# A change to a kernel

A Trainium2 kernel in raw Bass. Each change is traced through the code before it is run; then its result is given, and at the end why.

## The inputs

From the reference program:

~~~python
D_MODEL = 1024
BATCH = 1
SEQ = 512
DEPTH = 1
N_MEM = 256
D_MIX = D_MODEL
D_HYENA = D_MIX // 2
HYENA_GROUPS = 8
HYENA_ORDER = 2
D_MLSTM = D_MIX - D_HYENA
MLSTM_HEADS = 4
MLSTM_HEAD_DIM = D_MLSTM // MLSTM_HEADS
MLSTM_CHUNK = 64
FILTER_BANDS = 16
FILTER_EMB = 1 + 2 * FILTER_BANDS
FILTER_HIDDEN = 64
FILTER_DIRS = 2
FILTER_CH = HYENA_ORDER * FILTER_DIRS * D_HYENA
FILTER_OUT_SCALE = 0.05
DECAY_TARGET = 1e-2
SHORT_DECAY_PCT = 0.3
LONG_DECAY_PCT = 1.5
XATTN_HEADS = 4
XATTN_HEAD_DIM = D_MODEL // XATTN_HEADS
D_FF = 4 * D_MODEL
EPS = 1e-6
HY_COLS = (HYENA_ORDER + 1) * D_HYENA
ML_QK_COLS = 2 * D_MLSTM
ML_GATE_COLS = 4 * MLSTM_HEADS
D_IN_PROJ = HY_COLS + ML_QK_COLS + 2 * D_MLSTM + ML_GATE_COLS
DEPTH_2 = 2
CONV_WIDTH = 512
CONV_K = 3
SWA_HEADS = 8
SWA_KV_HEADS = 2
SWA_HEAD_DIM = 64
WINDOW = 128
SWA_BLOCK = 128
GLA_HEADS = 4
GLA_DK = 64
GLA_DV = 128
GLA_GATE_RANK = 16
GLA_GATE_TAU = 16.0
GLA_CHUNK = 64
MLA_HEADS = 4
MLA_Q_RANK = 256
MLA_NOPE = 64
def setup_inputs(seed=0):
    out = dict(first_inputs(seed))
    for name, value in second_inputs(seed + 1).items():
        if name != "x":
            out[name + "_2"] = value
    return out
def setup_inputs(seed=0):
    import zlib
    import numpy as np
    out = dict(_drawn_inputs(seed))
    spreads = {}
    factors = {'hy_filt_freq1': 8.0,
     'hy_filt_freq2': 8.0,
     'hy_norm_g': 4.785,
     'ml_conv_b': 5.215,
     'ml_norm_g': 4.918,
     'norm_x_g': 8.0,
     'norm_mem_g': 8.0,
     'norm_ff_g': 3.277,
     'ev_sinks_2': 8.0,
     'od_gla_b_gate_2': 7.186,
     'od_gla_norm_g_2': 8.0,
     'od_mla_q_norm_g_2': 8.0,
     'od_mla_kv_norm_g_2': 8.0}
    for name, (base, spread) in spreads.items():
        noise = np.random.default_rng([zlib.crc32(name.encode()), seed]).standard_normal(out[name].shape)
        drawn = base * np.exp(spread * noise) if base else spread * noise
        out[name] = jnp.asarray(drawn.astype(out[name].dtype))
    for name, factor in factors.items():
        out[name] = (out[name] * factor).astype(out[name].dtype)
    return out
~~~

## The kernel

This version passes the check below. Parts that the changes do not touch are left out, as marked.

~~~python
import math
from contextlib import ExitStack
import numpy as _np
import concourse.bass as bass
from concourse import mybir
P = 128
T = 512
D = 1024
KT = D // P
HALF = T // 2
HALVES = slice(0, HALF), slice(HALF, T)
N_MEM = 256
# ... lines 13 to 26 left out
for _name, _n in ([(n, 8) for n in ("norm_mix", "norm_x", "norm_mem", "norm_ff", "final", "mix_g0", "mix_g1", "mix_b0",
# ... lines 28 to 56 left out
    def bank(self, key):
        return self.banks[self.at[key] % len(self.banks)]
# ... lines 59 to 69 left out
def build(nc, x_in, mem_in, weights, params, small_w, const, dft, y_out):
    with ExitStack() as ctx:
# ... lines 72 to 81 left out
        A = Ring(psum_a, sem("a_done"), [sem(f"a_free{i}") for i in range(4)])
        B = Ring(psum_b, sem("b_done"), [sem(f"b_free{i}") for i in range(3)])
        G = Ring(psum_b + [psum_den], sem("g_done"), [sem(f"g_free{i}") for i in range(4)])
        X = sb("X", KT, T)
        U = sb("U", KT, T)
        MIX = sb("MIX", KT, T)
# ... lines 88 to 163 left out
        QX = m.take(8, T)
# ... lines 165 to 193 left out
        PTM = m.take(4, 1280)
        STM = m.take(2, 5, 8)
# ... lines 196 to 201 left out
        VML = m.take(4, T)
# ... lines 203 to 206 left out
        CQ, CKV, KR = VML[:, 0:2, :], VML[:, 2:3, :], VML[:, 3:4, :]
# ... lines 208 to 212 left out
        AT = MIX[:, :, :].rearrange("p a b -> p (a b)")
# ... lines 214 to 217 left out
        PTM_AT = (0, 128, 384, 768)
# ... lines 219 to 225 left out
        class Rows:
            def __init__(self, name, heads, stride, blocks, width, scale, prob, stat, mask, trans, ring=B):
                self.name, self.heads, self.stride, self.blocks = name, heads, stride, blocks
                self.width, self.scale, self.prob, self.stat, self.mask = width, scale, prob, stat, mask
                self.per_bank = 512 // stride
                self.banks = heads // self.per_bank
                self.trans, self.ring = trans, ring
            def view(self, b, h0, n):
                if self.prob is AT:
                    w = self.width(b)
                    return AT[:, PM_AT[b]:PM_AT[b] + 4 * w].rearrange("p (h w) -> p h w", w=w)[:, h0:h0 + n, :]
                return self.prob[:, b % 2, :].rearrange("p (h w) -> p h w", w=self.stride)[:, h0:h0 + n, 0:self.width(b)]
        def groups(b, heads, n):
            every = [(h, k) for h in range(heads) for k in range(n)]
            return [every[i:i + 4] for i in range(0, len(every), 4)]
        def by_key(blocks, n):
            return [[(i, k) for i in range(blocks)] for k in range(n)]
        XA = Rows("xa", 4, 256, 4, lambda h: 256, 256 ** -0.5, PX, STX, None, lambda h: by_key(4, 2))
        SWA = Rows("swa", 8, 256, 4, lambda b: 256 if b else 128, 64 ** -0.5, PES, STE, "band",
                   lambda b: groups(b, 8, 2 if b else 1), G)
        MLA = Rows("mla", 4, 512, 4, lambda b: 128 * (b + 1), 96 ** -0.5, AT, STM, "causal_add",
                   lambda b: groups(b, 4, b + 1) if b < 2 else [[(h, k) for k in range(b + 1)] for h in range(4)], G)
        def filter_ring(o, tt, d):
            return B if o and 2 * tt + d < 3 else A
        class Mlp:
            def __init__(self, name, groups, gated, norm, next_norm):
                self.name, self.groups, self.gated, self.norm, self.next_norm = name, groups, gated, norm, next_norm
                self.ups = ("gate", "up") if gated else ("up",)
                self.head = (("gate", 0), ("up", 0)) if gated else (("up", 0), ("up", 1))
                self.later_ups = [(what, j) for j in range(groups) for what in self.ups if (what, j) not in self.head]
                chunks = [(c, range(4 * c, 4 * c + 4)) for c in range(groups // 2)]
                both = [("both", range(2 * groups - 2, 2 * groups))] if groups % 2 else []
                self.low_steps = [(("low", c), tiles) for c, tiles in chunks] + both
                self.high_steps = both + [(("high", c), tiles) for c, tiles in chunks]
                self.down_panels = [key for key, _ in self.low_steps] + [key for key, _ in self.high_steps[len(both):]]
        FF = Mlp("ff", FF_GROUPS, False, "ff", "final")
        GLU0 = Mlp("glu0", GLU_GROUPS, True, "ln_mix0", "ln_ffn0")
        GLU1 = Mlp("glu1", GLU_GROUPS, True, "ln_mix1", "ln_ffn1")
        NORMS = ("mix", "mem", "x", "ff", "final", "ln_mix0", "ln_ffn0", "ln_mix1", "ln_ffn1")
        NORMS_LN = NORMS[5:]
        n_pieces = lambda name: 1 if name == "mem" else 2
        piece_no = {n: sum(n_pieces(m) for m in NORMS[:i]) for i, n in enumerate(NORMS)}
        PIECES = [(name, half) for name in NORMS for half in range(n_pieces(name))]
        PAIRED = ("mix", "x", "ff", "final")
        SUMMED = {"x": "out", "ff": "xo", "final": FF, "ln_mix0": "eo", "ln_ffn0": GLU0, "ln_mix1": "oo", "ln_ffn1": GLU1}
        HEAD = {"ff": ("ff", "up", 0), "final": "ea", "ln_mix0": ("glu0", "gate", 0), "ln_ffn0": "gqk", "ln_mix1": ("glu1", "gate", 0)}
# ... lines 272 to 278 stand in the diff
                return (source.name, "y", kt) if kt < 4 else (source.name, "z", half, (kt - 4) // 2)
            key = (source, kt, half)
            return key if key in A.at else (source, kt)
        block = ctx.enter_context(nc.Block())
        @block.tensor
        def _(pe):
            def reuse(R, key):
                bank = R.take(key)
                if R.uses_before(key):
                    pe.wait_ge(R.freed_sem(key), R.uses_before(key))
                return bank
            regular = [0]
            def panel(home=None):
                g = len(released)
                if home is None:
                    home = regular[0] % 2
                    regular[0] += 1
                pe.wait_ge(sem("panel_low"), g + 1)
                home_of.append(home)
                earlier.append(last_in.get(home))
                last_in[home] = g
                released.append(None)
                return HOMES[home], g
            def product(out, left, right, first, last):
                nc.tensor.matmul(out, left(0), right(0), start=first, stop=False)
                nc.tensor.matmul(out, left(0), right(1), start=False, stop=False)
                return nc.tensor.matmul(out, left(1), right(0), start=False, stop=last)
            def project_panel(name, q, rhs, width=T, first_wait=None, inside=None, after=None, home=None):
                w, g = panel(home)
                panel_of[name, q] = g
                w = w.rearrange("p l (k c) -> p l k c", k=KT)
                for pair in (((0, 1),) if first_wait else ((0,), (1,))):
                    banks = {m: reuse(A, (name, 2 * q + m)) for m in pair}
                    for kt in range(KT):
                        if first_wait:
                            first_wait(kt)
                        for m in pair:
                            last = product(banks[m][:, 0:width], lambda l: w[:, l, kt, m * P:(m + 1) * P],
                                           lambda l: rhs[:, l, kt, 0:width], kt == 0, kt == KT - 1)
                            if kt == KT - 1:
                                last.then_inc(A.done, 1)
                        if inside and kt == KT // 2 - 1:
                            inside(pair[0])
                    if after:
                        after(pair[0])
                released[g] = A.done, A.n
            def rows_panel(name, q, src, row_tiles, after=None):
# ... lines 326 to 328 left out
                for tt in range(row_tiles):
# ... lines 330 to 334 left out
                    if after:
                        after(tt)
                released[g] = A.done, A.n
            def half_panels(names, keys, homes, rhs, wait=None, inside=None, after=None, between=None):
                ws = []
                for half in range(2):
                    for n in range(2):
# ... lines 342 to 346 left out
                        for pair in (((0, 1),) if wait and n == 0 else ((0,), (1,))):
                            banks = {m: reuse(A, keys[n](m, half)) for m in pair}
                            for kt in range(KT):
# ... lines 350 to 356 left out
                                if inside and half + n == 0 and kt == KT // 2 - 1:
                                    inside()
                            if between and half:
                                between(2 * n + pair[0])
                        if after and half == 0:
                            after(n)
# ... lines 363 to 391 left out
                        tile_list[name].extend(((name, 2 * q + m), 2 * q + m, slice(0, T), q if m else None) for m in pair)
                    released[g] = A.done, A.n
                    q += 1
                if middle:
                    middle()
                if tail:
                    halves(q, homes=(None, IN_LAST) if tail in HEAD else None, between=sums_between(tail))
            def project_rows(name, panels, src, row_tiles):
                for q in range(panels):
                    w, g = panel()
                    panel_of.setdefault(name, g)
                    w = w.rearrange("p l (k c) -> p l k c", k=KT)
                    for tt in range(row_tiles):
                        bank = reuse(A, (name, q, tt))
                        for kt in range(KT):
                            last = product(bank[:, 0:PANEL_COLS], lambda l: src[:, l, kt, tt * P:(tt + 1) * P],
                                           lambda l: w[:, l, kt, :], kt == 0, kt == KT - 1)
                        last.then_inc(A.done, 1)
                    released[g] = A.done, A.n
            def norm_sum(name, half):
                bank = reuse(B, ("sum", name, half))
                n = piece_no[name] + half
                step = 2 if name in PAIRED else 1
                for kt in range(0, KT, step):
                    if name in PAIRED:
                        pe.wait_ge(sem("pair_summed"), 4 * (2 * PAIRED.index(name) + half) + kt // 2 + 1)
                    else:
                        pe.wait_ge(sem("squared"), 8 * n + kt + 1)
                    last = nc.tensor.matmul(bank[:, 0:HALF], ones, square_tile(kt), start=kt == 0, stop=kt == KT - step)
                last.then_inc(B.done, 1)
            def mean_sum(name, half):
                bank = reuse(B, ("mean", name, half))
                pe.wait_ge(sem("x_summed"), 2 * NORMS_LN.index(name) + half + 1)
                nc.tensor.matmul(bank[:, 0:HALF], ones, ROOT[:, HALVES[half]], start=True, stop=False)
                for kt in (KT - 2, KT - 1):
                    key = x_tile(name, kt, half)
                    pe.wait_ge(A.freed_sem(key), A.freed_at(key))
                    last = nc.tensor.matmul(bank[:, 0:HALF], ones, X[:, kt, HALVES[half]], start=False, stop=kt == KT - 1)
                last.then_inc(B.done, 1)
            def sums_between(name):
                def run(n):
                    if name in NORMS_LN and n == 0:
                        mean_sum(name, 0)
                    if n == sum_tile(name):
                        norm_sum(name, 0)
                return run
# ... lines 438 to 444 stand in the diff
                        pe.wait_ge(sem(f"low_{name}"), 8 * half + kt + 1)
                    else:
                        pe.wait_ge(sem(f"low_{name}" if kt % 2 else f"even_low_{name}"), 4 * half + kt // 2 + 1)
                return wait
            def low_whole(name):
                return lambda kt: pe.wait_ge(sem(f"low_{name}"), 8 * (n_pieces(name) - 1) + kt + 1)
            def keep_busy(n):
                data = ones_wide.bitcast(F16)[:, 0:T]
                for _ in range(n):
                    nc.tensor.matmul(psum_den[:, :], data[:, 0:P], data, start=True, stop=True)
            pe.wait_ge(sem("ones_set"), 1)
            keep_busy(10)
            norm_sum("mix", 0)
            keep_busy(32)
            first_in, first_banks = [], {}
            for half in range(2):
                for n, name in enumerate(("gate", ("in", 6))):
                    if half == 0:
                        w, g = panel()
                        panel_of[name] = g
                        first_in.append((w.rearrange("p l (k c) -> p l k c", k=KT), g))
                        for m in range(1 + n):
                            first_banks[n, m] = reuse(A, "gate" if n == 0 else ("in", 12 + m))
                    w, g = first_in[n]
                    for kt in range(KT):
                        if n == 0:
                            pe.wait_ge(sem(f"low_mix{half}"), kt + 1)
                        for m in range(1 + n):
                            last = product(first_banks[n, m][:, HALVES[half]], lambda l: w[:, l, kt, m * P:(m + 1) * P],
                                           lambda l: U16[:, l, kt, HALVES[half]], kt == 0, kt == KT - 1)
                            if half and kt == KT - 1:
                                last.then_inc(A.done, 1)
                    if half + n == 0:
                        norm_sum("mix", 1)
                    released[g] = A.done, A.n
            in_panel = []
            def in_tile(j, home=None):
                if j % 2 == 0:
                    w, g = panel(home)
                    panel_of["in", j // 2] = g
                    in_panel[:] = w.rearrange("p l (k c) -> p l k c", k=KT), g
                w, g = in_panel
                bank = reuse(A, ("in", j))
                for kt in range(KT):
                    last = product(bank[:, :], lambda l: w[:, l, kt, (j % 2) * P:(j % 2 + 1) * P], lambda l: U16[:, l, kt, :], kt == 0, kt == KT - 1)
                last.then_inc(A.done, 1)
# ... lines 491 to 549 left out
            def ml_turns(heads):
                for h in heads:
# ... lines 552 to 556 left out
            def head_sums(name, heads, sq, sel, R=B):
                bank = reuse(R, ("ss", name))
                for h in range(heads):
                    pe.wait_ge(sem(f"{name}_squared"), h + 1)
                    last = nc.tensor.matmul(bank[0:64, :], sel(h), sq(h), start=h == 0, stop=h == heads - 1)
                last.then_inc(R.done, 1)
            def head_roots(name, heads, rows, back, R=A):
                pe.wait_ge(sem(f"{name}_inverse"), 1)
                for h in heads:
# ... lines 566 to 613 left out
            for o in range(2):
# ... lines 615 to 627 left out
                if o:
                    norm_sum("mem", 0)
# ... lines 630 to 674 left out
            def row_program(R, score, meanwhile=None):
# ... lines 676 to 679 left out
                for b in range(R.blocks):
                    if b + 2 < R.blocks:
                        row_scores(R, b + 2, score)
                    row_turns(R, b)
                key = (R.name, "t", R.blocks - 1, len(R.trans(R.blocks - 1)) - 1)
                pe.wait_ge(B.freed_sem(key), B.freed_at(key))
            project_panel("km", 0, MEM16, N_MEM, first_wait=low_whole("mem"), home=IN_ARENA[0])
            norm_sum("x", 1)
# ... lines 688 to 844 left out
            project_panel("ev", 1, U16, after=lambda m: row_turns(SWA, 2) if m == 0 else None)
# ... lines 846 to 905 left out
                            pe.wait_ge(A.freed_sem(("gv", q, tt)), A.freed_at(("gv", q, tt)))
                for hh in range(2):
                    h = 2 * t + hh
                    bank = reuse(A, ("go", h))
                    for b in range(4):
                        at = AT[:, at_base(hh, 2 * b):at_base(hh, 2 * b) + P * (b + 1)].rearrange("p (i c) -> p i c", i=2)
                        out = bank[:, b * P:(b + 1) * P].rearrange("p (i c) -> p i c", i=2)
                        for st in range(b + 1):
                            last = nc.tensor.matmul(out, GV[:, st, h * P:(h + 1) * P], at[:, :, st * 64:(st + 1) * 64],
                                                    start=st == 0, stop=st == b)
                    last.then_inc(A.done, 1)
            for key in list(B.at)[-3:]:
                pe.wait_ge(B.freed_sem(key), B.freed_at(key))
            def gv0_after(tt):
                if tt == 1:
                    gla_scores(0)
                    gla_scores(1)
                elif tt == 2:
                    lat_sum()
                    gla_scores(2)
                elif tt == 3:
                    gla_scores(3)
            def gv1_after(tt):
                if tt == 2:
                    lat_roots()
                gla_scores(4 + tt)
            rows_panel("gv", 0, U16, 4, gv0_after)
            rows_panel("gv", 1, U16, 4, gv1_after)
            def gr0_after(m):
                if m == 0:
                    gla_outputs(0)
                gla_scores(8 + m)
            project_panel("gr", 0, U16, after=gr0_after)
            w, g = panel()
            panel_of["mla"] = g
            pe.wait_ge(sem("lat_low"), 3)
            uq = w[:, :, 0:1024].rearrange("p l (k c) -> p l k c", k=2)
            for h in range(4):
                bank = reuse(A, ("mq", h))
                for kt in range(2):
                    last = product(bank[:, :], lambda l: uq[:, l, kt, h * P:(h + 1) * P], lambda l: LAT16[:, l, kt, :], kt == 0, kt == 1)
                last.then_inc(A.done, 1)
                gla_scores(10 + h)
            for h in range(4):
                bank = reuse(A, ("mk", h))
                product(bank[0:64, :], lambda l: w[:, l, 1024 + 64 * h:1088 + 64 * h], lambda l: LAT16[:, l, 2, :], True, True).then_inc(A.done, 1)
# ... lines 952 to 964 stand in the diff
                for n in range(len(MLA.trans(b))):
                    key = ("mla", "t", b, n)
                    pe.wait_ge(G.freed_sem(key), G.freed_at(key))
            def gr1_after(m):
                if m:
                    return
                gla_scores(15)
                for tt in range(4):
                    bank = reuse(A, ("mv", tt))
                    product(bank[:, :], lambda l: LAT16[:, l, 2, tt * P:(tt + 1) * P], lambda l: w[:, l, 1280:1792], True, True).then_inc(A.done, 1)
                released[g] = A.done, A.n
                pe.wait_ge(sem("mla_q_ready"), 4)
                pe.wait_ge(sem("mla_kr_ready"), 4)
                for h in range(4):
                    pe.wait_ge(A.freed_sem(("mk", h)), A.freed_at(("mk", h)))
                row_scores(MLA, 0, score_mla)
                gla_outputs(1)
                row_scores(MLA, 1, score_mla)
                row_turns(MLA, 0)
                row_scores(MLA, 2, score_mla)
                head_sums("gla", 4, lambda h: KS[:, h, :], one_row, G)
                row_turns(MLA, 1)
                row_scores(MLA, 3, score_mla)
            project_panel("gr", 1, U16, after=gr1_after)
            head_roots("gla", range(3), RINV[0:64, :], row_back)
            row_turns(MLA, 2)
            head_roots("gla", (3,), RINV[0:64, :], row_back)
            for tt in range(4):
# ... lines 993 to 1002 stand in the diff
                    tail="ln_mix1")
            mlp(GLU1)
            mean_sum("ln_ffn1", 1)
            norm_sum("ln_ffn1", 1)
        def when_free(eng, R, key):
            eng.wait_ge(R.freed_sem(key), R.freed_at(key))
        def when_done(eng, R, key):
            eng.wait_ge(R.done, R.done_at(key))
        BIAS = {"ln_mix0": "mix_b0", "ln_ffn0": "ffn_b0", "ln_mix1": "mix_b1", "ln_ffn1": "ffn_b1"}
        GAIN = {"ln_mix0": "mix_g0", "ln_ffn0": "ffn_g0", "ln_mix1": "mix_g1", "ln_ffn1": "ffn_g1"}
        in_qk = lambda kt, half: QK[:, kt, HALVES[half]]
        in_qx = lambda kt, half: QX[:, kt, HALVES[half]]
        in_nt = lambda kt, half: NT[:, kt, HALVES[half]]
        in_x = lambda kt, half: X[:, kt, HALVES[half]]
        in_mem = lambda kt, half: MEM[:, kt, :]
        @block.scalar
        def _(act):
            steps = [0]
            def link(ins):
                steps[0] += 1
                ins.then_inc(sem("act_step"), 1)
                act.wait_ge(sem("act_step"), steps[0])
            def squares(name, half, src, ready=None):
                n = piece_no[name] + half
                if n:
                    when_done(act, B, ("sum",) + PIECES[n - 1])
                for kt in range(KT):
                    if ready:
                        ready(kt)
                    nc.scalar.activation(square_tile(kt), src(kt, half), ACT.Square).then_inc(sem("squared"), 1)
            def root_table():
                nc.scalar.activation(TABLE[:, :], EPS[:, 0:1], ACT.Sqrt)
            def root(name, half, eps=0):
                key = ("sum", name, half)
                when_done(act, B, key)
                nc.scalar.activation(ROOT[:, HALVES[half]], B.bank(key)[:, 0:HALF], ACT.Sqrt, bias=EPS[:, eps:eps + 1], scale=1.0 / D)\
                    .then_inc(B.freed_sem(key), 1)
            def split(g):
                act.wait_ge(landed[g % 2], 16 * (g // 2 + 1))
                if earlier[g] is not None:
                    act.wait_ge(*released[earlier[g]])
                nc.scalar.activation(HOMES[home_of[g]][:, 0, :], W[g % 2][:, :], ACT.Copy, scale=W_SCALE).then_inc(sem("panel_high"), 1)
            def used(name, n=0):
                split(panel_of[name] + n + 2)
            def high(ready, n, out, src, signal, bias=None):
                act.wait_ge(ready, n)
# ... lines 1049 to 1070 left out
            def row_exps(R, b):
# ... lines 1072 to 1075 left out
                for h in range(R.heads):
# ... lines 1077 to 1079 left out
            def row_copies(R, b):
                for n, grp in enumerate(R.trans(b)):
                    key = (R.name, "t", b, n)
                    when_done(act, R.ring, key)
                    bank = R.ring.bank(key)
                    h0, k0 = grp[0]
                    cols = slice(b * P, (b + 1) * P)
                    whole = bank[:, :].rearrange("p (s c) -> p s c", s=4)
                    if R is XA:
                        last = nc.scalar.activation(PTX[:, 2 * b + n, :], bank[:, :], ACT.Copy)
                    elif R is SWA and b:
                        last = nc.scalar.activation(PTE[:, 2 * h0:2 * h0 + 4, cols], whole, ACT.Copy)
                    elif R is SWA:
                        last = nc.scalar.activation(PTE[:, 2 * h0 + 1:2 * h0 + 8:2, cols], whole, ACT.Copy)
                    else:
                        w = R.width(b)
                        heads = len(grp) * P // w
                        last = nc.scalar.activation(PTM[:, h0:h0 + heads, PTM_AT[b]:PTM_AT[b] + w],
                                                    bank[:, 0:heads * w].rearrange("p (h w) -> p h w", w=w), ACT.Copy)
                    last.then_inc(R.ring.freed_sem(key), 1)
            def row_program(R, meanwhile=None):
                row_exps(R, 0)
                for b in range(R.blocks):
                    if b + 1 < R.blocks:
                        row_exps(R, b + 1)
                    row_copies(R, b)
# ... lines 1106 to 1142 left out
            def layer_norm(name, meanwhile=None):
                n = NORMS_LN.index(name)
                root_table()
                for half in range(2):
                    squares(name, half, in_x, lambda kt: act.wait_ge(sem("centred"), 16 * n + 8 * half + kt + 1))
# ... lines 1148 to 1150 left out
                    for kt in range(KT):
                        x, bias = in_x(kt, half), par(BIAS[name], kt)
# ... lines 1153 to 1164 left out
            squares("mix", 0, in_x, lambda kt: act.wait_ge(sem(f"x_landed0_{kt // 2}"), 16))
# ... lines 1166 to 1171 left out
            squares("mix", 1, in_x)
# ... lines 1173 to 1271 left out
            def ml_high(heads):
                for h in heads:
# ... lines 1274 to 1314 left out
            squares("x", 0, in_x, lambda kt: when_free(act, A, x_tile("x", kt, 0)))
            split(panel_of["out"] + 5)
            root("x", 0)
            for kt in range(KT):
                high_tile("x", 0, kt, in_qx, U16)
# ... lines 1320 to 1345 left out
            squares("x", 1, in_x, lambda kt: when_free(act, A, x_tile("x", kt, 1)))
# ... lines 1347 to 1350 left out
            for kt in range(KT):
                high_tile("x", 1, kt, in_qx, U16)
# ... lines 1353 to 1363 left out
            row_copies(XA, 0)
# ... lines 1365 to 1367 left out
            row_copies(XA, 1)
# ... lines 1369 to 1371 left out
            row_copies(XA, 2)
            ox_high(1)
            vm_copy(3)
            row_copies(XA, 3)
# ... lines 1376 to 1387 left out
            norm("ff", in_x, in_nt, U16, lambda: first_tiles(FF, 0, 0))
            mlp(FF)
            norm("final", in_x, in_x, U16, lambda: copy_tiles("ea", lambda j: EV[:, EA[j], :], tile_list["ea"][:2]))
# ... lines 1391 to 1409 left out
            row_copies(SWA, 0)
# ... lines 1411 to 1413 left out
            row_copies(SWA, 1)
            used(("ev", 5))
            row_exps(SWA, 3)
            row_copies(SWA, 2)
            ev_copy(1)
            row_copies(SWA, 3)
# ... lines 1420 to 1485 left out
            when_done(act, G, "lat_ss")
            nc.scalar.activation(ROOT[0:64, :], G.bank("lat_ss")[0:64, :], ACT.Sqrt, bias=EPS[0:64, 0:1]).then_inc(G.freed_sem("lat_ss"), 1)
            gv_copy(0, 3)
            gla_exps(5)
            gv_copy(1, 0)
            gla_exps(6)
            used(("gv", 0))
            gv_copy(1, 1)
            gla_exps(7)
            gv_copy(1, 2)
            gla_exps(8)
            for n in range(3):
                key = ("lat", n // 2)
                high(A.freed_sem(key), A.freed_at(key), LAT16[:, 0, n, :], CQN[:, n, :], "lat_high")
            gv_copy(1, 3)
            gla_exps(9)
            used(("gv", 1))
            go_copy(0)
            go_copy(1)
            gla_exps(10)
            gr_copy(0)
            gr_copy(1)
            gla_exps(11)
            used(("gr", 0))
            for idx in range(12, 16):
                gla_exps(idx)
            for h in range(4):
                copy_out(A, ("mk", h), KML[0:64, h, :], A.bank(("mk", h))[0:64, :], scale=DESCALE)
            gr_copy(2)
            act.wait_ge(sem("mla_kr_ready"), 4)
            for tt in range(4):
                copy_out(A, ("mv", tt), VML[:, tt, :], A.bank(("mv", tt))[:, :], scale=DESCALE)
            used("mla")
            row_exps(MLA, 0)
            go_copy(2)
            go_copy(3)
            for h in range(4):
                when_free(act, A, ("go", h))
                nc.scalar.activation(KS[:, h, :], OGL[:, h, :], ACT.Square).then_inc(sem("gla_squared"), 1)
            row_exps(MLA, 1)
            row_copies(MLA, 0)
            root_rows("gla", ROOT[0:64, :], P, G)
            row_exps(MLA, 2)
            row_copies(MLA, 1)
            row_exps(MLA, 3)
# ... lines 1531 to 1539 stand in the diff
            used("oo", 1)
            for n in range(2):
                split(head_panel("ln_mix1", n))
            layer_norm("ln_mix1", lambda: first_tiles(GLU1, 0, 0))
            mlp(GLU1)
            layer_norm("ln_ffn1")
        @block.vector
        def _(dve):
            steps = [0]
            def link(ins):
                steps[0] += 1
                ins.then_inc(sem("dve_step"), 1)
                dve.wait_ge(sem("dve_step"), steps[0])
            def inverse(name, half):
                when_free(dve, B, ("sum", name, half))
                link(nc.vector.reciprocal(RINV[:, HALVES[half]], ROOT[:, HALVES[half]]))
            def split(g):
                home = HOMES[home_of[g]]
                dve.wait_ge(sem("panel_high"), g + 1)
                nc.vector.scalar_tensor_tensor(out=home[:, 1, :], in0=W[g % 2][:, :], scalar=W_SCALE, in1=home[:, 0, :],
                                               op0=ALU.mult, op1=ALU.subtract).then_inc(sem("panel_low"), 1)
            def used(name, n=0):
                split(panel_of[name] + n + 2)
            def used_all(name, panels):
                for q in range(panels):
                    used(name, q)
            def low(ready, n, out, src, high_part, signal):
                dve.wait_ge(sem(ready), n)
                nc.vector.tensor_tensor(out, src, high_part, ALU.subtract).then_inc(sem(signal), 1)
            def gain_tiles(name, half, src, out, gain, late={}):
                here = name in BIAS and name != "ln_ffn1"
                for kt in range(KT):
                    nc.vector.scalar_tensor_tensor(out=out(kt, half), in0=src(kt, half), scalar=par(gain, kt), in1=RINV[:, HALVES[half]],
                                                   op0=ALU.mult, op1=ALU.mult).then_inc(sem(f"gained_{name}"), 1)
                    if here and kt % 2:
                        x = out(kt - 1, half)
                        dve.wait_ge(sem(f"high_{name}"), 8 * half + kt)
                        nc.vector.scalar_tensor_tensor(out=U16[:, 1, kt - 1, HALVES[half]], in0=x, scalar=par(BIAS[name], kt - 1),
                                                       in1=U16[:, 0, kt - 1, HALVES[half]], op0=ALU.add, op1=ALU.subtract)\
                            .then_inc(sem(f"even_low_{name}"), 1)
                    if kt in late:
                        late[kt]()
            late_at = {"ff": (1, 3, 5), "final": (1, 4), "ln_mix0": (1, 5), "ln_mix1": (1, 5), "ln_ffn0": (4,), "ln_ffn1": (6,)}
            def norm(name, src, out, gain):
                first, second = arrivals(name)
                at = sum_tile(name) + 1
# ... lines 1586 to 1589 left out
                for half in range(2):
                    if name in NORMS_LN:
                        centre(name, half)
                    if half == 0:
                        for add in second[:at]:
                            add()
                    inverse(name, half)
                    assert half or len(late_at[name]) == len(second) - at
                    late = dict(zip(late_at[name], second[at:])) if half == 0 else {}
                    gain_tiles(name, half, src, out, gain, late)
# ... lines 1600 to 1652 left out
            def row_max(R, b):
# ... lines 1654 to 1674 left out
                link(nc.vector.tensor_reduce(st[:, 0, 0:R.heads], R.view(b, 0, R.heads), AX, ALU.max))
# ... lines 1676 to 1678 left out
                nc.vector.tensor_scalar(st[:, 1, 0:R.heads], st[:, 0, 0:R.heads], -1.0, None, ALU.mult).then_inc(sem(f"{R.name}_max"), 1)
            def row_norm(R, b):
# ... lines 1681 to 1684 left out
                link(nc.vector.reciprocal(st[:, 0, 0:R.heads], st[:, 2, 0:R.heads]))
                for h in range(R.heads):
# ... lines 1687 to 1689 left out
            def row_program(R, meanwhile=()):
                row_max(R, 0)
                for b in range(R.blocks):
                    if b + 1 < R.blocks:
# ... lines 1694 to 1750 left out
            def layer_norm(name):
                norm(name, in_x, in_x, GAIN[name])
# ... lines 1753 to 1755 left out
            for half in range(2):
                inverse("mix", half)
                gain_tiles("mix", half, in_x, in_qk, "norm_mix")
# ... lines 1759 to 1919 left out
            def ml_low(heads):
                for h in heads:
# ... lines 1922 to 1959 left out
                dve.wait_ge(sem("product"), 8 * o + 4 * kt + 4)
                for y, h in ((YC, HC), (YS, HSN)):
                    nc.vector.tensor_tensor(h[:, kt, :], y[kt], y[2 + kt], ALU.add)
                    last = nc.vector.tensor_tensor(h[:, 2 + kt, :], y[kt], y[2 + kt], ALU.subtract)
                last.then_inc(sem("mirrored"), 1)
            ml_scale()
            for o in range(2):
                butterflies("zspec", o, 0)
                if o == 0:
                    ml_low(range(3))
                dve.wait_ge(sem("taps"), 8 * (o + 1))
                butterflies("spec", o, 0, (lambda: ml_low((3,))) if o == 0 else None)
                multiply(o, 0)
                dve.wait_ge(sem("sine_parts"), 4 * o + 2)
                butterflies("zspec", o, 1)
                mirror(o, 0)
                butterflies("spec", o, 1)
                multiply(o, 1)
                mirror(o, 1)
                if o == 0:
                    filter_windows(1, range(3))
                for ct in range(4):
                    key = ("y", o, ct)
                    when_done(dve, A, key)
                    if o:
                        dve.wait_ge(sem("z_gated"), ct + 1)
                    z = HY[:, ct, :].rearrange("p (t a) -> p a t", a=2)
                    nc.vector.scalar_tensor_tensor(out=z, in0=z, scalar=par(f"skip{o}", ct),
                                                   in1=A.bank(key)[:, :].rearrange("p (a t) -> p a t", a=2),
                                                   op0=ALU.mult, op1=ALU.add).then_inc(A.freed_sem(key), 1)
                if o == 0:
                    dve.wait_ge(sem("mirrored"), 2)
                    filter_windows(1, range(3, 8))
                    used(("og", 1))
            inverse_rows("hy", ZT[0:64, 2, :], ZT[0:64, 3, :])
            for ct in range(4):
                scale_rows(("rn", "hy", ct), HY[:, ct, :], HY[:, ct, :], par("hy_norm", ct), B)
            for ct in range(4):
                low("hy_high", ct + 1, MIX16[:, 1, ct, :], HY[:, ct, :], MIX16[:, 0, ct, :], "hy_low")
            inverse("mem", 0)
            gain_tiles("mem", 0, in_mem, in_mem, "norm_mem")
            first, second = arrivals("x")
            for add in first[:4]:
                add()
            split(panel_of["out"] + 4)
            for add in first[4:]:
# ... lines 2006 to 2014 stand in the diff
                    dve.wait_ge(sem("high_km"), j + 1)
                    nc.vector.scalar_tensor_tensor(out=KM16[:, 1, j, :], in0=A.bank(("km", j))[:, 0:N_MEM], scalar=DESCALE,
                                                   in1=KM16[:, 0, j, :], op0=ALU.mult, op1=ALU.subtract).then_inc(A.freed_sem(("km", j)), 1)
            def qx_low(q):
                for j in (2 * q, 2 * q + 1):
                    dve.wait_ge(sem("high_qx"), j + 1)
                    nc.vector.scalar_tensor_tensor(out=QX16[:, 1, j, :], in0=A.bank(("qx", j))[:, :], scalar=DESCALE,
                                                   in1=QX16[:, 0, j, :], op0=ALU.mult, op1=ALU.subtract).then_inc(A.freed_sem(("qx", j)), 1)
                used(("qx", q))
            def ox_low(h):
                for j in (2 * h, 2 * h + 1):
                    dve.wait_ge(sem("high_ox"), j + 1)
                    nc.vector.tensor_tensor(MIX16[:, 1, j, :], A.bank(("ox", j))[:, :], MIX16[:, 0, j, :], ALU.subtract)\
                        .then_inc(A.freed_sem(("ox", j)), 1)
            used(("km", 0))
            used(("km", 1))
            inverse("x", 1)
            km_low(0)
            gain_tiles("x", 1, in_x, in_qx, "norm_x")
            km_low(1)
            used(("km", 2))
            km_low(2)
            used(("km", 3))
            km_low(3)
            qx_low(0)
            qx_low(1)
            row_max(XA, 0)
            row_norm(XA, 0)
            qx_low(2)
            row_max(XA, 1)
            row_norm(XA, 1)
            used(("vm", 0))
            qx_low(3)
            row_max(XA, 2)
            row_norm(XA, 2)
            used(("vm", 1))
            ox_low(0)
            row_max(XA, 3)
            row_norm(XA, 3)
            used(("vm", 2))
            ox_low(1)
            used(("vm", 3))
            ox_low(2)
            ox_low(3)
            norm("ff", in_x, in_nt, "norm_ff")
            mlp(FF)
            norm("final", in_x, in_x, "final")
# ... lines 2062 to 2219 left out
            row_max(MLA, 0)
            used("mla")
            row_norm(MLA, 0)
            row_max(MLA, 1)
            when_done(dve, A, ("go", 3))
            row_max(MLA, 2)
            row_norm(MLA, 1)
            inverse_rows("gla", RINV[0:64, :], ROOT[0:64, :], G)
            row_max(MLA, 3)
            row_norm(MLA, 2)
            for h in range(4):
                scale_rows(("rn", "gla", h), OGL[:, h, :], OGL[:, h, :], par("gla_norm"))
                if h == 2:
                    row_norm(MLA, 3)
# ... lines 2234 to 2236 left out
            output_low("om", 4, 4)
# ... lines 2238 to 2242 left out
        def _(pool):
# ... lines 2244 to 2292 left out
            def odd_low(name):
                for half in range(2):
                    for kt in range(1, KT, 2):
                        pool.wait_ge(sem(f"high_{name}"), 8 * half + kt + 1)
                        nc.gpsimd.tensor_tensor(U16[:, 1, kt, HALVES[half]], in_x(kt, half), U16[:, 0, kt, HALVES[half]], ALU.subtract)\
                            .then_inc(sem(f"low_{name}"), 1)
            def rescale(name):
                for n in range(2 * KT):
                    kt, half = n % KT, n // KT
                    x = in_x(kt, half)
                    if name not in NORMS_LN:
# ... lines 2304 to 2308 left out
                    if name in NORMS_LN and kt % 2 == 0:
# ... lines 2310 to 2314 left out
            for name, src in (("x", in_qx), ("ff", in_nt)):
# ... lines 2316 to 2318 left out
            def sum_x(name, half):
                out = ROOT[:, HALVES[half]]
                for kt in range(KT - 2):
                    when_free(pool, A, x_tile(name, kt, half))
                    if kt:
                        ins = nc.gpsimd.tensor_tensor(out, in_x(0, half) if kt == 1 else out, in_x(kt, half), ALU.add)
# ... lines 2325 to 2335 left out
            for half in range(2):
                sum_pairs("final", half)
                norm_low("final", in_x, U16, (half,))
# ... lines 2339 to 2441 left out
def _params(a):
# ... lines 2443 to 2449 left out
    for name, key, layer in (("norm_mix", "norm_mix_g", 0), ("norm_x", "norm_x_g", 0), ("norm_mem", "norm_mem_g", 0),
# ... lines 2451 to 2547 left out
~~~

## The check

Each version is built for the chip and then run in the instruction-level simulator with its race detector on. The run must end, and the outputs must be finite and agree with the reference within bounds. A version can fail by a data race, a semaphore race, a deadlock, NaN or inf, wrong values, a read of memory that it has not written, or a refusal by the build. The simulator fills memory that was never written with NaN and refuses most reads of bytes that still belong to an earlier tile.

## Change 1, to the kernel above

~~~diff
--- before.py
+++ after.py
@@ -272,7 +272,7 @@
         def head_panel(name, n):
             return panel_of[HEAD[name]] + n
         def sum_tile(name):
-            return 1 if name in NORMS_LN or name == "x" else 0
+            return 1 if name in NORMS_LN else 0
         def x_tile(name, kt, half):
             source = SUMMED[name]
             if source in (FF, GLU0, GLU1):
@@ -438,7 +438,7 @@
             def second_sums(name):
                 if name in NORMS_LN:
                     return dict(inside=lambda: mean_sum(name, 1), after=lambda n: norm_sum(name, 1) if n == 0 else None)
-                return dict(after=lambda n: norm_sum(name, 1) if n == 0 else None)
+                return dict(inside=lambda: norm_sum(name, 1))
             def low_halves(name):
                 def wait(kt, half):
                     if name not in NORMS_LN:
@@ -952,13 +952,14 @@
             gla_scores(14)
             def score_mla(out, b, h):
                 return nc.tensor.matmul(out, QM[0:96, h, b * P:(b + 1) * P], KML[0:96, h, 0:(b + 1) * P], start=True, stop=True)
-            def om_block(b):
-                for h in range(4):
-                    bank = A.bank(("om", h)) if b else reuse(A, ("om", h))
-                    for kt in range(b + 1):
-                        c = PTM_AT[b] + kt * P
-                        last = nc.tensor.matmul(bank[:, b * P:(b + 1) * P], VML[:, kt, h * P:(h + 1) * P], PTM[:, h, c:c + P],
-                                                start=kt == 0, stop=kt == b)
+            def om_blocks(blocks, heads):
+                for h in heads:
+                    for b in blocks:
+                        bank = A.bank(("om", h)) if b else reuse(A, ("om", h))
+                        for kt in range(b + 1):
+                            c = PTM_AT[b] + kt * P
+                            last = nc.tensor.matmul(bank[:, b * P:(b + 1) * P], VML[:, kt, h * P:(h + 1) * P], PTM[:, h, c:c + P],
+                                                    start=kt == 0, stop=kt == b)
                     if b == 3:
                         last.then_inc(A.done, 1)
             def turned_back(b):
@@ -993,10 +994,11 @@
                 pe.wait_ge(A.freed_sem(("mv", tt)), A.freed_at(("mv", tt)))
             for b in range(3):
                 turned_back(b)
-                om_block(b)
+            om_blocks(range(3), range(3))
             row_turns(MLA, 3)
+            om_blocks(range(3), (3,))
             turned_back(3)
-            om_block(3)
+            om_blocks((3,), range(4))
             for key in list(G.at)[-4:]:
                 pe.wait_ge(G.freed_sem(key), G.freed_at(key))
             project("oo", 8, MIX16, first_wait=lambda kt: (pe.wait_ge(sem("gla_low"), kt + 1) if kt < 4 else copied("om")(kt - 4)),
@@ -1531,9 +1533,9 @@
             gr_copy(3)
             row_copies(MLA, 2)
             used(("gr", 1))
-            row_copies(MLA, 3)
             for h in range(4):
                 high(sem("gla_mixed"), h + 1, MIX16[:, 0, h, :], OGL[:, h, :], "gla_high")
+            row_copies(MLA, 3)
             output_high("om", 4, 4)
             used("oo", 0)
             act.wait_ge(sem("gla_low"), 4)
@@ -2006,9 +2008,9 @@
                 add()
             second[0]()
             split(panel_of["out"] + 5)
-            second[1]()
             inverse("x", 0)
-            gain_tiles("x", 0, in_x, in_qx, "norm_x", {3: second[2]})
+            gain_tiles("x", 0, in_x, in_qx, "norm_x", {1: second[1]})
+            second[2]()
             second[3]()
             def km_low(q):
                 for j in (2 * q, 2 * q + 1):
~~~

### Trace

1. Hunks in diff order.
- `sum_tile("x")` goes from 1 to 0. This sets where PE issues `norm_sum("x", 0)` (B bank, `pair_summed`).
- `second_sums` for non-LN names: `norm_sum(name, 1)` moves from after panel n = 0 to `inside` (half 0, n 0, kt 3).
- `om_block(b)` becomes `om_blocks(blocks, heads)`, heads outermost: A banks `("om", h)`, reading `VML` and `PTM`.
- PE tail: blocks 0 to 2 for heads 0 to 2, then `row_turns(MLA, 3)`, then head 3, then block 3.
- ACT: `row_copies(MLA, 3)` moves behind the four `high(sem("gla_mixed"), ...)` writes of `MIX16[:, 0, h, :]`.
- DVE: `second[1]()` moves behind `inverse("x", 0)` into gain tile 1, and `second[2]()` moves behind the gain tiles.

2. `sum_tile("x") = 0`. PE runs `between(0)` in half 1 after its first tile, so it asks for `pair_summed` of x half 0. ACT's `squares("x", 0, ...)` waits for `x_tile("x", kt, 0)` to be freed. DVE performs every `first` add before `second[0]()`. Could PE wait on something it issues later? Half 0 tiles are already issued, and `second[0]` comes after all of `first`. On the printed lines there is no cycle.

3. ACT runs `split(panel_of["out"] + 5)` before `root("x", 0)`. That split may wait for a panel release. After the sum PE can go on to half 1 tiles 1 to 3, whose banks follow the half 0 tiles freed by `first`. Nothing there needs DVE's `inverse("x", 0)`. DVE's later `second[1..3]` still find their tiles produced. `gain_tiles(..., {1: second[1]})` calls it once at kt = 1, and `second[2]()` and `second[3]()` follow, so all four run.

4. Does anything overtake the half 1 adds? `squares("x", 1, ...)` waits with `when_free(act, A, x_tile("x", kt, 1))` for each tile. Half 0 gain writes `QX[:, kt, 0:256]` from X half 0, while the late add touches half 1. These are disjoint.

5. `inside=lambda: norm_sum(name, 1)`. The caller fires at `half + n == 0 and kt == KT // 2 - 1`. With `wait` given the pair is `(0, 1)`, so it fires once. The sum goes to a B bank, while the open groups are in A banks. For "final" Pool runs `sum_pairs("final", 0)`, `norm_low` half 0, then `sum_pairs` half 1. These need squares and adds, not the panel's result. ACT's body of `norm`, where the `meanwhile` call is placed, is left out, so the order of `squares(.., 1)` against `first_tiles` cannot be read. The LN path already splits its sums in another way and gives no answer here. No printed line makes a cycle.

6. `om_blocks` by hand. The line `if b == 3` stands at the level of `for b`, inside `for h`. Call (range(3), range(3)) ends each head with b = 2, so there is no increment. Call (range(3), (3,)) likewise gives none. Call ((3,), range(4)) gives b = 3 and four increments. The total is 4, as before.

7. Ring order. `reuse(A, ("om", h))` runs at b = 0 only, in order 0, 1, 2, 3. `row_turns(MLA, 3)` uses ring G, since `MLA` is built with G, so it takes no A bank in between. om 3 follows `("rn", "gla", 3)`, freed by DVE's last `scale_rows`. That comes after `row_norm(MLA, 3)`, which needs only ACT's exps. There is no deadlock.

8. Accumulation. Each (h, b) group is `start=kt == 0`, `stop=kt == b`, and is finished before the next begins in that bank. The Trainium skill's PSUM page says a first matmul clears bits, not data, over the bank. Closed groups in other columns therefore keep their sums. Head-major order is sound. `turned_back(0..2)` precedes the first call and `turned_back(3)` precedes block 3, so the `PTM` reads are covered.

9. ACT's reorder, deadlock side. `gla_mixed` 4 needs `scale_rows` for head 3, hence `head_roots("gla", (3,))`, which PE issues before `row_turns(MLA, 3)`. None of that needs `row_copies(MLA, 3)`, so ACT reaches it.

10. ACT's reorder, memory side. What does `row_turns(MLA, 3)` read? `MLA` has `prob` AT, and `view` returns `AT[:, PM_AT[b]:PM_AT[b] + 4 * w]`. With b = 3, w = 512, that is 2048 elements. AT is `MIX[:, :, :].rearrange("p a b -> p (a b)")`, 8 × 512 = 4096 elements. The declaration of MIX16 is left out. Its name and its shape [2, 8, 512] in two bytes, 16 KiB, exactly the size of a 4-byte MIX, mark it as the halfword view of MIX. That is taken as the working reading.

11. Ranges in 4-byte elements of MIX: `MIX16[:, 0, 0:4, :]` is 4 × 512 × 2 B = 4096 B, elements 0 to 1023. The low parts `MIX16[:, 1, 0:4, :]` start at 8192 B, elements 2048 to 3071. `PM_AT` is not printed. Can a run of 2048 within 4096 miss both? To miss the first it must start at 1024 or later, and then it ends at 3072 or later and covers 2048 to 3071. So block 3 of the probabilities overlaps the high or the low writes, wherever it lies.

12. What orders those writes after the transposes? Before the change, `row_copies(MLA, 3)` did, through `when_done(act, R.ring, key)` for each of four G keys, ahead of the highs. The lows follow `gla_high`, so they inherited it. After the change the highs wait for `gla_mixed` only. ACT has passed `row_copies(MLA, 2)`, which covers block 2's transposes but not block 3's.

13. Does `gla_mixed` bring the order some other way? `scale_rows` for heads 0 to 2 precedes DVE's `row_norm(MLA, 3)`, so `gla_mixed` 1 can arrive even before block 3 is normalised. Head 3 rests on `head_roots`, issued ahead of the transposes. PE meanwhile still has `turned_back` waits and 18 om matmuls before `row_turns(MLA, 3)`, which makes the overwrite likely as well as unordered. The lines that issue `gla_mixed` and the gla lows are left out. An added wait there on G's block 3 keys would have had no purpose before.

14. Weighing. The om regrouping, ring order and x-norm moves hold. The removed order between PE's reads of AT block 3 and the writes into MIX16 is the fault. The detector should report it as unordered access to SBUF, ahead of the wrong values that would follow. What stays uncertain is the unseen declaration of MIX16. The forecast is a data race.

Verdict before the run: it fails with a data race (chance of passing: 22 in 100).

### Result

The version failed with a data race.

~~~text
RaceCondition: Single-core race (core 0)
WRITE(MIX) without proper synchronization with prior op WRITE(MIX) which is DVE instruction #1083, but this WRITE is only synchronized with DVE instructions through #1081.
Prior Instruction I-16508 : DVE TensorScalarPtr out=[dt.float32@MIX_set+2048:[[4096, 128], [1, 512]]] in=[dt.float32@MIX_set+2048:[[4096, 128], [1, 512]], dt.float32@ARENA_set+5161:[[20800, 128], [1, 1]]] op0=AluOpType.mult reverse0=False op1=AluOpType.bypass reverse1=False apply_transpose=False is_tensor_scalar_addr=False is_scalar_tensor_tensor=False is_tensor_tensor_scan=False negate_second_output=False 
Current Instruction I-16516 : DVE TensorTensor wait:S[gla_high]>=1 out=[dt.float16@MIX_set+4096:[[8192, 128], [1, 512]]] in=[dt.float32@ARENA_set+18528:[[20800, 128], [1, 512]], dt.float16@MIX_set:[[8192, 128], [1, 512]]] op=AluOpType.subtract  update:S[gla_low]++1
~~~

## Trying a fix

Steps 11 and 12 found it: `MIX_set+2048` is `row_norm(MLA, 3)`, fp16 `MIX_set+4096` the first gla low; DVE is covered through #1081, not #1083. The lows must wait for block 3's last transpose on G; a wait on DVE lets ACT's highs stay early.

~~~diff
--- before.py
+++ after.py
@@ -2232,4 +2232,6 @@
             for h in range(4):
                 scale_rows(("rn", "gla", h), OGL[:, h, :], OGL[:, h, :], par("gla_norm"))
+                if h == 3:
+                    when_done(dve, G, ("mla", "t", 3, 3))
                 if h == 2:
                     row_norm(MLA, 3)
~~~

The last of four G groups completes after every block 3 transpose, and those follow the normalised writes, so both are ordered before the lows. The highs cover elements 0 to 1023, clear of block 3 at 2048. A new deadlock is the risk: PE needs only banks freed by `row_copies(MLA, 2)` and scaled heads 0 to 2 to reach these transposes, so none appears. A second hidden race remains possible in the left-out lines. Chance of passing: 88 in 100.

The patched version passed the check.

The run confirms that the wait orders the lows behind block 3; the patched version was not run on a chip. It cures the fault and keeps every hunk. The same wait on ACT ahead of the highs should also serve, but was not run. The lines that issue the gla lows and the body of `row_turns` are left out, so the place of the lows after this loop, and PE's wait for the normalised block, are inferred and borne out only by the pass. "block 3 at 2048" is a guess, since `PM_AT` is left out. "PE needs only banks freed" is false: PE also waits for `("mv", tt)` to be freed. ACT issues those copies before `row_copies(MLA, 2)`, so the finding of no deadlock stands.

## Why change 1 failed

The deciding rule, from the message, is that a later DVE write over the same bytes still needs proven completion of the earlier one. Before the change `gla_high` carried that proof: ACT's `when_done(act, R.ring, key)` in `row_copies(MLA, 3)` came ahead of the highs, and PE's transposes consume the normalised block.

On a chip (not run) this DVE pair, issued in order on a strict FIFO, is the lesser danger. The same missing order lets the low overwrite probabilities that PE has yet to transpose. The Trainium skill's architecture overview calls unsynchronised access by independent engines a real hazard.

The trace in hindsight. Steps 10 to 13 decided it: the size argument in 11 (2048 of 4096 elements must meet the highs or the lows) and the lost wait in 12. The message confirms the fp16 view of MIX that step 10 took from a name, and shows a block write at element 2048, where the lows begin.

The trace named PE's reads against the MIX16 writes. The message names DVE's write of the block against DVE's low, the same lost order; step 13 came near it with "even before block 3 is normalised". Recounted: 18 om matmuls, four G keys and four increments all hold.

Steps 2, 3, 5 and 13 rested partly on left-out lines. The patched version passes with every edit of the change in place, ACT's reorder included. For this check that settles the doubts on the norm sums and om grouping, and it shows that the early highs needed no added wait of their own.

To carry over. When an engine's wait is moved behind signals it used to precede, list what each signal carried for its waiters, and compare byte ranges of all views of the shared buffer, including earlier writes by the waiting engine itself.
